# A change to a kernel

A Trainium2 kernel in raw Bass. Each change is traced through the code before it is run; then its result is given, and at the end why.

## The inputs

From the reference program:

~~~python
D_MODEL = 1024
BATCH = 1
SEQ = 1024
DEPTH = 2
HEAD_DIM = 64
Q_HEADS = 8
KV_HEADS = 2
GROUP = Q_HEADS // KV_HEADS
ATTN_WIDTH = Q_HEADS * HEAD_DIM
KV_WIDTH = KV_HEADS * HEAD_DIM
WINDOW = 128
BLOCK = 128
POOL_WIDTH = D_MODEL - ATTN_WIDTH
POOL_WINDOWS = (2, 4, 8, 16)
POOL_GROUPS = len(POOL_WINDOWS)
POOL_GC = POOL_WIDTH // POOL_GROUPS
EVEN_IN = ATTN_WIDTH + 2 * KV_WIDTH + ATTN_WIDTH + POOL_WIDTH + POOL_WIDTH
EVEN_MIX = ATTN_WIDTH + POOL_WIDTH
CONV_WIDTH = D_MODEL
CONV_K = 31
ODD_IN = 3 * CONV_WIDTH
EPS = 1e-6
NEG = -1e30
N_EVEN = (DEPTH + 1) // 2
N_ODD = DEPTH // 2
DEPTH_2 = 1
N_META = 16
D_MIX = D_MODEL
D_ATTN = D_MIX // 2
N_ATTN_HEADS = D_ATTN // HEAD_DIM
D_CONV = D_MIX - D_ATTN
N_CONV_GROUPS = D_CONV // HEAD_DIM
CONV_WIDTH_2 = 3
D_FF = 4 * D_MODEL
Q_BLOCK = 128
EPS_2 = 1e-5
NEG_INF = -1e30
D_IN_PROJ = 3 * D_ATTN + N_ATTN_HEADS + 3 * D_CONV
_drawn_inputs = setup_inputs
def setup_inputs(seed=0):
    out = dict(first_inputs(seed))
    for name, value in second_inputs(seed + 1).items():
        if name != "x":
            out[name + "_2"] = value
    return out
def setup_inputs(seed=0):
    import zlib
    import numpy as np
    out = dict(_drawn_inputs(seed))
    spreads = {}
    factors = {'a_sinks': 3.003,
     'c_ln_b': 3.596,
     'norm_mix_g_2': 3.249,
     'out_norm_g_2': 40.784,
     'norm_mlp_g_2': 12.432,
     'final_norm_g_2': 19.163}
    for name, (base, spread) in spreads.items():
        noise = np.random.default_rng([zlib.crc32(name.encode()), seed]).standard_normal(out[name].shape)
        drawn = base * np.exp(spread * noise) if base else spread * noise
        out[name] = __import__('jax').numpy.asarray(drawn.astype(out[name].dtype))
    for name, factor in factors.items():
        out[name] = (out[name] * factor).astype(out[name].dtype)
    return out
~~~

## The kernel

This version passes the check below. Parts that the changes do not touch are left out, as marked.

~~~python
from contextlib import ExitStack
import concourse.bass as bass
from concourse import mybir
ALU = mybir.AluOpType
ACT = mybir.ActivationFunctionType
AX = mybir.AxisListType
F32 = mybir.dt.float32
F32R = mybir.dt.float32r
BF16 = mybir.dt.bfloat16
I32 = mybir.dt.int32
P = 128
S = 1024
D = 1024
KD = D // P
NB = S // P
HALF = 512
HD = 64
HEADS = 8
GROUP = 4
META = 16
L = META + S
LP = 9 * P
MA = (META + HALF) // 2
DF = 4 * D
TAPS = 31
NEG = -1e30
WINDOWS = (2, 4, 8, 16)
EPS_A, EPS_B = 1e-6, 1e-5
QK_SCALE = HD ** -0.5
C_IN0 = 0
C_OUT0 = C_IN0 + 18
C_IN1 = C_OUT0 + KD
C_OUT1 = C_IN1 + 3 * KD
C_IN2 = C_OUT1 + KD
C_OUT2 = C_IN2 + 25
C_MLP = C_OUT2 + KD
FG = 4
NG = DF // (FG * P)
C_END = C_MLP + 2 * NG * FG
Q0, K0, V0, U0, GB0, GA0 = 0, 4, 5, 6, 10, 14
# ... lines 41 to 47 stand in the diff
ORDER0 = [*range(GB0), *range(GA0, GA0 + 4), *range(GB0, GA0)]
WORDER = [C_IN0 + n for n in ORDER0]
P_OUT0 = (len(WORDER), len(WORDER) + KD)
WORDER += 2 * list(range(C_OUT0, C_IN1))
P_IN1A = len(WORDER)
WORDER += [C_IN1 + 3 * g + n for g in GLU_ORDER for n in (1, 0)]
P_IN1B = len(WORDER)
WORDER += [C_IN1 + 3 * g + n for g in GLU_ORDER[:5] for n in (1, 0)]
P_GATEA = len(WORDER)
WORDER += [C_IN1 + 3 * g + 2 for g in range(KD)]
P_IN1C = len(WORDER)
WORDER += [C_IN1 + 3 * g + n for g in GLU_ORDER[5:] for n in (1, 0)]
P_OUT1A = len(WORDER)
WORDER += list(range(C_OUT1, C_IN2))
P_GATEB = len(WORDER)
WORDER += [C_IN1 + 3 * g + 2 for g in range(KD)]
P_IN2A = len(WORDER)
WORDER += list(range(C_IN2, C_IN2 + 8))
P_OUT1B = len(WORDER)
WORDER += list(range(C_OUT1, C_IN2))
P_KA = len(WORDER)
WORDER += list(range(C_IN2 + 17, C_IN2 + 21))
P_IN2B = len(WORDER)
WORDER += list(range(C_IN2, C_IN2 + 8)) + list(range(C_IN2 + 17, C_IN2 + 21))
P_REST = len(WORDER)
REST = [*range(C_IN2 + 8, C_IN2 + 17), *range(C_IN2 + 21, C_IN2 + 25)]
WORDER += REST
P_OUT2 = len(WORDER)
WORDER += list(range(C_OUT2, C_MLP))
P_MLP = len(WORDER)
WORDER += list(range(C_MLP, C_END))
P_END = len(WORDER)
JOBS = [(OUT0, k, 0) for k in range(KD)] + [(OUT0, k, 1) for k in range(KD)]
JOBS += [(n, g, 0) for g in GLU_ORDER for n in (N_B, N_A)]
JOBS += [(n, g, 1) for g in GLU_ORDER[:5] for n in (N_B, N_A)]
JOBS += [(N_G, g, 0) for g in range(KD)]
JOBS += [(n, g, 1) for g in GLU_ORDER[5:] for n in (N_B, N_A)]
JOBS += [(OUT1, k, 0) for k in range(KD)]
JOBS += [(N_G, g, 1) for g in range(KD)]
JOBS += [(IN2, c, 0) for c in range(8)]
JOBS += [(OUT1, k, 1) for k in range(KD)]
JOBS += [(IN2, c, 0) for c in range(17, 21)]
JOBS += [(IN2, c, 1) for c in (*range(8), *range(17, 21))]
# ... lines 91 to 100 stand in the diff
USE.update({C_OUT2 + n: USE0 + 18 + len(REST) + n for n in range(KD)})
USE_MLP = USE0 + 18 + len(REST) + KD
X_IN0, X_OUT0, X_IN1, X_OUT1, X_IN2, X_MLP = 0, (8, 16), (24, 32), (40, 56), (48, 64), 72
G_PRE0, G_POST0, G_PRE1, G_POST1, G_DWB, G_LNG, G_LNB, G_MIX, G_OUTN, G_MLP = range(10)
NGAIN = 10
NW = 3
N_PRE0, N_MLP = range(2)
H_POST0, H_PRE1, H_LN, H_POST1, H_MIX = range(5)
LA = LB = 264
SQ_BANK = {(0, H_POST0): 6, (0, H_PRE1): 6, (0, H_LN): 6, (0, H_POST1): 5, (0, H_MIX): 5,
           (1, H_POST0): 5, (1, H_PRE1): 6, (1, H_LN): 7, (1, H_POST1): 7, (1, H_MIX): 7}
ADD_BANK = {(0, H_POST0): 7, (1, H_POST0): 7, (0, H_POST1): 6, (1, H_POST1): 4}
SCALED_BANKS = {(0, H_PRE1): (6, 7), (1, H_PRE1): (6, 7), (0, H_MIX): (5, 6), (1, H_MIX): (6, 7)}
GATED_BANKS = ((5, 6), (6, 7))
class Signal:
    def __init__(self, sem):
        self.sem = sem
        self.n = 0
    def by(self, ins):
        self.n += 1
        ins.then_inc(self.sem, 1)
        return self.n
def pieces(lo, hi):
    while lo < hi:
        end = min(hi, (lo // HALF + 1) * HALF)
        yield lo, end
        lo = end
def build(nc, x, meta, weights, gains, taps, pool_w, pool_scale, conv_w, b_f, sinks, final_g, out):
    with ExitStack() as ctx:
        top = [-(-nc.sbuf_base // 64) * 64]
        def fixed(name, shape, dt=F32):
            t = nc.alloc_sbuf_tensor_at(name, shape, dt, offset=top[0])
            size = 2 if dt == BF16 else 4
            for n in shape[1:]:
                size *= n
            top[0] += -(-size // 32) * 32
            return t
        def at(name, shape, offset, dt=F32):
            return nc.alloc_sbuf_tensor_at(name, shape, dt, offset=offset)
        o_x = top[0]
        X = fixed("X", [P, KD, S])
        o_xh = top[0]
# ... lines 143 to 173 left out
        assert area + 75904 <= nc.sbuf_usable_end, (area, nc.sbuf_usable_end)
# ... lines 175 to 186 left out
        G1 = at("G1", [P, KD, TAPS - 1 + S], area)
# ... lines 188 to 191 left out
        TAPW = at("TAPW", [P, KD, TAPS], area + 74688)
        ONES = at("ONES", [P, P], o_dist)
        XMT = G1[0:META, 1, TAPS - 1:]
        K2 = at("K2", [P, 4, L], area + 16896)
        KL2 = at("KL2", [P, 4, L], area + 16896, F32R)
        CU = G1[:, 0:4, 0:L]
# ... lines 198 to 221 left out
        CVL = at("CVL", [P, 4, TAPS - 1 + S], area, F32R)[:, :, 0:L]
# ... lines 223 to 237 left out
        def bank(b, n=1):
            return PS[:, b * HALF:(b + n) * HALF]
# ... lines 240 to 295 left out
        tap_added = sem("tap_added")
        diag_ready = sem("diag_ready")
        taps_run = sem("taps_run")
        group_ready = sem("group_ready")
# ... lines 300 to 363 left out
            half, i = (0, r) if r < len(UNITS2[0]) else (1, r - len(UNITS2[0]))
            at_col, tiles = 0, []
            for j in UNITS2[half][i]:
                q0 = max(half * HALF, P * j - META)
                w = (half + 1) * HALF - q0
                tiles.append((j, q0, at_col, w))
                at_col += w
            return h, half, tiles, at_col, i == 0, i == len(UNITS2[half]) - 1
        def half_end(m):
            return (m // 2) * PER_HEAD + (len(UNITS2[0]) if m % 2 == 0 else PER_HEAD) - 1
        ORDER2 = (4, 5, 6, 7, 0, 1, 2, 3)
        MAXES = {}
        for c in range(1, PAIRS):
            for t in range(2 * NB):
                MAXES[2 * PER_HEAD * (c - 1) + 8 + t + t // NB] = (2 * c + t // NB, t % NB)
        TURNS = {2 * PER_HEAD * (c - 1) + n: 2 * c + e for c in range(1, PAIRS) for e, n in ((0, 16), (1, 25))}
        W_DONE = [(psum_full, USE0 + c + 1) for c in range(P_OUT0[0])]
        n = 0
        for p in range(P_OUT0[0], P_REST):
            n += 1
            W_DONE.append((half_full, n))
        n = USE0 + 18
        kinds = [1] * FG
        for _ in range(NG - 1):
            kinds += [1] * FG + [2] * FG
        kinds += [2] * FG
        for uses in [1] * (P_MLP - P_REST) + kinds:
            n += uses
            W_DONE.append((psum_full, n))
        def tokens(h):
            return slice(h * HALF, (h + 1) * HALF)
        def conv_out(h):
            return slice(0, HALF) if h == 0 else slice(TAPS - 1 + HALF, TAPS - 1 + S)
        def taps_of(h):
            return [*range(1, TAPS), 0] if h == 0 else list(range(TAPS))
        def ring(job):
            return bank(JOB[job] % 4)
        def wait_full(eng, job):
            eng.wait_ge(half_full, JOB[job] + 1)
        def wait_freed(eng, job):
            n = JOB[job]
            eng.wait_ge(bank_free[n % 4], n // 4 + 1)
# ... lines 406 to 412 stand in the diff
        def beyond(c):
            return bank((6, 4)[c % 2] if c < 8 else 6)[:, 0:LB]
        def slot_queries(eng, h):
            c, e = divmod(h, 2)
            own, other = slice(HD * e, HD * (e + 1)), slice(HD * (1 - e), HD * (2 - e))
            eng.wait_ge(kq_lo, 2 * c + 2)
            eng.dma_start(QQ[e][own, :].bitcast(F32), QH2[own, :].bitcast(F32)).then_inc(slot_in[e], 16)
            eng.dma_start(QQ[e][other, :].bitcast(F32), QH2[own, :].bitcast(F32)).then_inc(slot_in[e], 16)
            eng.dma_start(QM[e][own, :].bitcast(F32), QL2[own, c, :].bitcast(F32)).then_inc(slot_in[e], 16)
        @block.sync
        def _(sp):
            for b in range(NB):
                sp.dma_start(XTOK[:, b, :], x[b * P:(b + 1) * P, :]).then_inc(x_in[b], 16)
            def load(p):
                u = p % NW
                if p >= NW:
                    sp.wait_ge(*W_DONE[p - NW])
                sp.dma_start(WRAW[:, u, :], weights[WORDER[p]]).then_inc(w_in[u], 16)
            def keep_x(k):
                if k == 0:
                    sp.wait_ge(x_split, X_IN2[1] + KD)
                sp.dma_start(XD[:, k, :], X[:, k, :]).then_inc(x_kept, 16)
            def keep_cum():
                sp.wait_ge(cum_hi, 1)
                sp.dma_start(CUMD[:, 0, :], CUMH[:].bitcast(F32)).then_inc(cum_kept, 16)
                sp.wait_ge(cum_lo, 1)
                sp.dma_start(CUMD[:, 1, :], CUML[:].bitcast(F32)).then_inc(cum_kept, 16)
                sp.wait_ge(cum_kept, 32)
            def extended(c):
                r = c % 2
                sp.wait_ge(ext_init, 1 if r == 0 else 4)
                sp.wait_ge(cum_kept, 32)
                sp.wait_ge(kq_hi, 2 * c + 2)
                if c >= 2:
                    sp.wait_ge(s2_full, 2 * PER_HEAD * (c - 1))
                for e in range(2):
                    own, first = slice(HD * e, HD * (e + 1)), HD * (1 - e)
                    sp.dma_start(KE[r][e][own, 0:L].bitcast(F32), KH2[own, :].bitcast(F32)).then_inc(ext_in[r], 16)
                    sp.dma_start(QE[r][e][own, :].bitcast(F32), QH2[own, :].bitcast(F32)).then_inc(ext_in[r], 16)
                    sp.dma_start(KE[r][e][first:first + 2, 0:L].bitcast(F32), CUMD[2 * c + e]).then_inc(ext_in[r], 16)
            def slots(h):
                c, e = divmod(h, 2)
# ... lines 455 to 519 left out
        def _(pool):
            made = Signal(consts)
            def const(ins):
                pool.wait_ge(made.sem, made.by(ins))
# ... lines 524 to 543 left out
                const(g.memset(INVC[:, t:t + 1], 1.0 / (t + 1)))
            const(g.iota(DIST[:], pattern=[[8, 2 * P]], base=-8 * P, channel_multiplier=-8,
                         allow_small_or_imprecise_dtypes=True))
            const(g.affine_select(out=DIST[:], in_=DIST[:], compare_op=ALU.is_ge, fill=NEG, base=P,
                                  pattern=[[-1, 2 * P]], channel_multiplier=1))
            const(g.affine_select(out=DIST[:], in_=DIST[:], compare_op=ALU.is_ge, fill=NEG, base=-1,
                                  pattern=[[1, 2 * P]], channel_multiplier=-1))
            def high(p):
                u = p % NW
                if p >= NW:
                    pool.wait_ge(*W_DONE[p - NW])
                g.dma_start(WH[:, u, :], weights[WORDER[p]]).then_inc(w_hi[u], 16)
            def low(p):
                u, n = p % NW, p // NW + 1
                pool.wait_ge(w_in[u], 16 * n)
                pool.wait_ge(w_hi[u], 16 * n)
                g.tensor_tensor(WL[:, u, :], WRAW[:, u, :], WH[:, u, :].bitcast(F32), ALU.subtract)\
                    .then_inc(w_ready, 1)
            inited = Signal(sem_init)
            def init(ins):
                pool.wait_ge(inited.sem, inited.by(ins))
            def ones_and_zeros(t, e):
                first = HD * (1 - e)
                t = t[first:first + HD, :]
                init(g.memset(t.bitcast(F32), 0.0))
                return g.affine_select(out=t, in_=t.bitcast(F32), compare_op=ALU.is_ge, fill=1.0, base=-2, pattern=[[0, S]],
                                       channel_multiplier=1)
            def init_extended(r):
                for e in range(2):
                    first = HD * (1 - e)
                    init(g.memset(KE[r][e][:, L:LP].bitcast(F32), 0.0))
                    init(g.memset(KE[r][e][first:first + HD, :].bitcast(F32), 1.0))
                    init(ones_and_zeros(QE[r][e], e))
            def init_slot(e):
                init(g.memset(KK[e][:, L:LP].bitcast(F32), 0.0))
                init(ones_and_zeros(QM[e], e))
            def initialized(n):
                g.memset(SMALL[:, 95:96], 0.0).then_inc(ext_init, 1)
                pool.wait_ge(ext_init, n)
            def diagonals(b):
                if b == 0:
                    pool.wait_ge(taps_in, 16)
# ... lines 586 to 593 stand in the diff
                    g.tensor_scalar(diagonal(b, i - TAP_BATCH[part]), IDENT[:], TAPW[:, c, j:j + 1], None, ALU.mult)\
                        .then_inc(diag_ready, 1)
            def add_tap(n):
                h, i = n // (TAPS - 1), n % (TAPS - 1) + 1
                pool.wait_ge(tap_product, TAPS * h + i + 1)
                if i >= 2:
                    pool.wait_ge(tap_added, n)
# ... lines 601 to 607 stand in the diff
                    low(p - 1)
                for n, q in enumerate(ADDS):
                    if q == p:
                        add_tap(n)
                for b in BUILT.get(p, ()):
                    diagonals(b)
                if p == P_REST + 5:
                    pool.wait_ge(x_kept, 16 * KD)
                    g.memset(VX[:, :, :, HD:2 * HD], 1.0).then_inc(vx_init, 1)
                    pool.wait_ge(vx_init, 1)
                    for n in range(2):
                        own = slice(HD * n, HD * (n + 1))
                        other = slice(HD * (1 - n), HD * (2 - n))
                        init(g.memset(HN[own, n, :], 1.0 / HD))
                        init(g.memset(HN[other, n, :], EPS_B / HD))
                if p == P_REST + 9:
                    pool.wait_ge(cum_kept, 32)
                    init_extended(0)
                    initialized(1)
                if p == P_OUT2 + 1:
                    pool.wait_ge(psum_full, USE[C_OUT2])
                    init_slot(0)
                    initialized(2)
                    init_slot(1)
                    initialized(3)
                    init_extended(1)
                    initialized(4)
            low(P_END - 1)
        @block.tensor
        def _(pe):
            full = Signal(psum_full)
            def transposes_in():
                pe.wait_ge(consts, 2)
                for b in range(NB):
                    if b >= 2:
                        pe.wait_ge(evacuated, b - 1)
                    pe.wait_ge(x_in[b], 16)
                    for k in range(KD):
                        last = nc.tensor.transpose(slot(b)[:, k * P:(k + 1) * P], XTOK[:, b, k * P:(k + 1) * P], IDENT[:])
                    full.by(last)
            def three(dst, wh, wl, xh, xl, first, last, cols=None):
# ... lines 649 to 653 left out
            def chunk(p, x_ready, meta=False, hooks=None):
# ... lines 655 to 658 left out
                for k in range(KD):
                    for hook in (hooks or {}).get(k, ()):
# ... lines 661 to 742 left out
            def block0():
# ... lines 744 to 751 left out
                def pool_mix(g):
                    if g == 0:
                        pe.wait_ge(evacuated, USE0 + 18)
                    elif g == 1:
                        pe.wait_ge(s0_max, UNITS0)
                    elif g == 2:
# ... lines 758 to 775 left out
                def beside(t, part):
                    n = 2 + 2 * t + part
# ... lines 778 to 795 left out
                    if t >= 1:
                        pe.wait_ge(pt0_copied, t)
                    first = 1 if t < 2 else 0
                    for j in range(GROUP):
                        for h in range(first, 2):
                            m = nc.tensor.transpose(bank(4, 2)[:, (2 * j + h) * P:(2 * j + h + 1) * P],
                                                    SS0[:, t % 2, j, h * P:(h + 1) * P], IDENT[:])
                    m.then_inc(pt0_ready, 1)
                def values(t):
                    n, half = divmod(t, 2)
                    first = 1 if n == 0 else 0
                    pe.wait_ge(pt0_copied, t + 1)
                    if t >= 1:
                        pe.wait_ge(yt0_ready, t)
                    for j in range(GROUP):
                        for h in range(first, 2):
                            m = nc.tensor.matmul(bank(6)[:, j * HD:(j + 1) * HD], PT0[:, 2 * j + h, :],
                                                 VT0[:, n - 1 + h, half * HD:(half + 1) * HD],
                                                 start=h == first, stop=h == 1)
                    m.then_inc(o0_ready, 1)
                def turn(t):
                    pe.wait_ge(yt0_ready, t + 1)
                    if t >= 1:
                        pe.wait_ge(ya_ready, t)
                    for m_ in range(2):
                        m = nc.tensor.transpose(bank(7)[:, m_ * P:(m_ + 1) * P], YT0[:, t % 2, m_ * P:(m_ + 1) * P],
                                                IDENT[:])
                    m.then_inc(ya_turned, 1)
                scores(0)
                gate_steps(0, (0, 1))
                for t in range(UNITS0):
                    if t + 1 < UNITS0:
                        scores(t + 1)
                    beside(t, 0)
                    keys_down(t)
                    beside(t, 1)
                    values(t)
                    if t >= 1:
                        turn(t - 1)
                turn(UNITS0 - 1)
                pool_mix(2)
                pool_mix(3)
# ... lines 838 to 847 stand in the diff
                                         skip_group_check=True)
                if end == KD:
                    m.then_inc(mu_sum, 1)
            def run_taps(b):
                n, part = divmod(b, 6)
                c, h = TAP_GROUPS[n]
# ... lines 854 to 865 stand in the diff
            def meta_in2():
                pe.wait_ge(m_scaled, 1)
                for k in range(KD):
                    m = nc.tensor.transpose(bank(7)[:, k * META:(k + 1) * META], XMT[:, k * P:(k + 1) * P],
                                            IDENT[0:META, 0:META])
                m.then_inc(m_turned, 1)
            def out0():
                for k in range(KD):
                    half_job(P_OUT0[0] + k, (OUT0, k, 0), X_OUT0[0] if k == 0 else None,
                             ((0, meta_in2),) if k == 6 else ())
                for k in range(KD):
                    hooks = {0: ((4, lambda: half_sum(0, H_POST0)),), 4: ((5, lambda: half_sum(0, H_PRE1)),)}.get(k, ())
                    half_job(P_OUT0[1] + k, (OUT0, k, 1), X_OUT0[1] if k == 0 else None, hooks)
                    if k == 0:
                        half_wide(0, H_POST0)
                    if k == 4:
                        half_wide(0, H_PRE1)
            def in1():
                for i in range(2 * KD):
                    hooks = {0: ((4, lambda: half_sum(1, H_POST0)),),
                             4: ((5, lambda: half_sum(1, H_PRE1)),)}.get(i, ())
                    half_job(P_IN1A + i, ((N_B, N_A)[i % 2], GLU_ORDER[i // 2], 0), X_IN1[0] if i == 0 else None, hooks)
                    if i == 0:
                        half_wide(1, H_POST0)
                    if i == 4:
                        half_wide(1, H_PRE1)
                    if i >= 8 and i % 2 == 0:
                        run_taps((i - 8) // 2)
                for i in range(10):
                    half_job(P_IN1B + i, ((N_B, N_A)[i % 2], GLU_ORDER[i // 2], 1), X_IN1[1] if i == 0 else None)
                    if i in (0, 2):
                        run_taps(4 + i // 2)
                for k in range(KD):
                    half_job(P_GATEA + k, (N_G, k, 0))
                mean1(0, 0, KD)
                for i in range(6):
                    hooks = {3: ((4, lambda: half_sum(0, H_LN)),), 4: ((2, lambda: half_wide(0, H_LN)),)}.get(i, ())
                    half_job(P_IN1C + i, ((N_B, N_A)[i % 2], GLU_ORDER[5 + i // 2], 1), None, hooks)
            def out1_in2():
                for k in range(KD):
                    half_job(P_OUT1A + k, (OUT1, k, 0), X_OUT1[0] if k == 0 else None)
                for k in range(KD):
                    hooks = {0: ((6, lambda: half_sum(0, H_POST1)),), 1: ((2, lambda: half_wide(0, H_POST1)),),
                             4: ((1, lambda: half_sum(0, H_MIX)),), 5: ((1, lambda: half_wide(0, H_MIX)),)}.get(k, ())
                    half_job(P_GATEB + k, (N_G, k, 1), None, hooks)
                for b in range(6, 12):
                    run_taps(b)
                pe.wait_ge(m_split, 1)
                pe.wait_ge(group_ready, 2)
                for c in range(8):
# ... lines 916 to 922 stand in the diff
                for c in range(4):
                    hooks = ((6, lambda: half_sum(1, H_POST1)),) if c == 0 else ()
                    key_job(P_KA + c, (IN2, 17 + c, 0), (IN2, 16 + c if c else 6, 0), hooks)
                    if c == 0:
                        half_wide(1, H_POST1)
                half_sum(1, H_MIX)
                half_wide(1, H_MIX)
                for i, c in enumerate((*range(8), *range(17, 21))):
                    half_job(P_IN2B + i, (IN2, c, 1), X_IN2[1] if i == 0 else None)
            def max_tile(h, i):
                r, e = (h // 2) % 2, h % 2
                q = QE[r][e][:, i * P:(i + 1) * P]
                hi = META + P * (i + 1)
                if i == 0:
                    pe.wait_ge(ext_in[r], 96 * (h // 4 + 1))
                    if h == 0:
                        pe.wait_ge(v2_taken, 12)
                behind = 2 if h < 2 else 1
                if NB * h + i >= behind:
                    pe.wait_ge(m2_part, NB * h + i + 1 - behind)
                if i == 0 and h >= 1:
                    pe.wait_ge(m2_lo, h)
                def masked(q, dst, a, b, hi):
                    m = nc.tensor.matmul(dst, q, KE[r][e][:, a:b], start=True, stop=True)
                    if b > hi - P:
                        x = max(a, hi - P)
                        m = nc.tensor.matmul(dst[:, x - a:b - a], IDENTB[:], MASKB[:, x - (hi - P):b - (hi - P)],
                                             start=False, stop=True, skip_group_check=True)
                    return m
                for a, b in pieces(0, min(hi, S)):
                    m = masked(q, bank(max_bank(h, i), 2)[:, a:b], a, b, hi)
                if i == 0:
                    m = masked(QE[r][e][:, S - P:S], bank(6)[:, hi:hi + META], S, L, L)
                m.then_inc(m2_full, 1)
            def max_turn(h):
                pe.wait_ge(m2_neg, h + 1)
                nc.tensor.transpose(bank(6)[0:NB, 0:P], SMALL[:, 32:40], IDENT[:]).then_inc(m2_turned, 1)
            def value_turn(n):
                c, g = divmod(n, 3)
                b = 6 + n % 2
                if g == 0:
# ... lines 964 to 1154 left out
        def _(act):
# ... lines 1156 to 1202 left out
                sk = SMALL[:, 32 + 4 * (t % 4):36 + 4 * (t % 4)]
                nc.scalar.activation(sk, sk, ACT.Exp).then_inc(p0_ready, 1)
            weights0(0)
            for t in range(UNITS0):
                act.wait_ge(pt0_ready, t + 1)
                if t >= 1:
                    act.wait_ge(o0_ready, t)
                if t < 2:
                    for j in range(GROUP):
                        ins = nc.scalar.copy(PT0[:, 2 * j + 1, :], bank(4, 2)[:, (2 * j + 1) * P:(2 * j + 2) * P])
                else:
                    ins = nc.scalar.copy(PT0[:].rearrange("p a b -> p (a b)"), bank(4, 2))
                ins.then_inc(pt0_copied, 1)
                if t + 1 < UNITS0:
                    weights0(t + 1)
                if t % 4 == 3:
                    act.wait_ge(evacuated, USE0 + 14 + t // 4 + 1)
                    g = P0[:, GB0 + t // 4, :]
                    nc.scalar.activation(g, g, ACT.Silu).then_inc(gate_done, 1)
            for h in range(2):
                for k in range(KD):
                    if h == 0 and k == 0:
                        act.wait_ge(ya_ready, UNITS0)
                    if h == 1 and k == 0:
                        act.dma_start(TAPW[:], taps).then_inc(taps_in, 16)
                        act.dma_start(XMT, meta).then_inc(meta_in, 16)
                    if h == 0 and k >= 4:
                        act.wait_ge(pool_taken, k - 3)
                    half_hi(h, k, P0[:, GA0 + k if k < 4 else GB0 + k - 4, tokens(h)])
            def half_out(h, stage, e, k):
                job = (stage, k, h)
                wait_full(act, job)
                half_square(h, e, k, ring(job))
                freed_by(nc.scalar.copy(YG[:, k, tokens(h)], ring(job)), job)
            def new_squares(h, e, ks):
                for k in ks:
                    act.wait_ge(h_new[h], KD * (e == H_MIX) + k + 1)
                    half_square(h, e, k, X[:, k, tokens(h)])
            def scaled_hi(h, e, ks):
                for k in ks:
                    act.wait_ge(h_scaled[h], KD * (e == H_MIX) + k + 1)
# ... lines 1244 to 1250 stand in the diff
                    j = taps_of(h)[i]
                    tap, col = TAPW[:, ADD_GROUP, j:j + 1], G1[:, ADD_GROUP, h * HALF + j:(h + 1) * HALF + j]
                    if i == 0:
                        wait_freed(act, (N_A, ADD_GROUP, h))
                        act.wait_ge(h_sum[1], H_PRE1 + 1)
                        if h == 1:
                            act.wait_ge(tap_added, TAPS - 1)
                        nc.scalar.activation(SSUMH[1], col, ACT.Identity, scale=tap,
                                             bias=GAINS[:, G_DWB, ADD_GROUP:ADD_GROUP + 1]).then_inc(tap_product, 1)
                    else:
                        if i >= 3:
                            act.wait_ge(tap_added, (TAPS - 1) * h + i - 2)
                        nc.scalar.activation(SQH[:, 1, i % 2, :], col, ACT.Copy, scale=tap).then_inc(tap_product, 1)
                    made[0] += 1
            def sigmoid_b(h, i):
                job = (N_B, GLU_ORDER[i], h)
                wait_full(act, job)
                freed_by(nc.scalar.activation(G1[:, GLU_ORDER[i], TAPS - 1 + h * HALF:TAPS - 1 + (h + 1) * HALF], ring(job),
                                              ACT.Sigmoid), job)
            act.wait_ge(x_split, X_OUT0[1] + KD)
            for k in range(KD):
                half_out(0, OUT0, H_POST0, k)
                if k == 1:
                    act.wait_ge(meta_in, 16)
                    act.wait_ge(astep.sem, astep.by(nc.scalar.activation(XMT, XMT, ACT.Square,
                                                                        accum_out=SMALL[0:META, 72:73])))
                    act.dma_start(XMT, meta).then_inc(meta_in, 16)
                if k == 3:
                    nc.scalar.activation(SMALL[0:META, 73:74], SMALL[0:META, 72:73], ACT.Sqrt, scale=1.0 / D,
                                         bias=EPS[0:META, 1:2]).then_inc(m_root, 1)
                if k == 6:
                    act.wait_ge(m_turned, 1)
                    for n in range(KD):
                        ins = nc.scalar.activation(XHM[:, n, 0:META], bank(7)[:, n * META:(n + 1) * META], ACT.Copy,
                                                   scale=GAINS[:, G_MIX, n:n + 1])
                    ins.then_inc(m_hi, 1)
            half_root(0, H_POST0)
            half_out(1, OUT0, H_POST0, 0)
            half_out(1, OUT0, H_POST0, 1)
            new_squares(0, H_PRE1, range(4))
            half_out(1, OUT0, H_POST0, 2)
            new_squares(0, H_PRE1, range(4, KD))
            half_out(1, OUT0, H_POST0, 3)
            half_root(0, H_PRE1)
            half_out(1, OUT0, H_POST0, 4)
            scaled_hi(0, H_PRE1, range(4))
            half_out(1, OUT0, H_POST0, 5)
            scaled_hi(0, H_PRE1, range(4, KD))
            half_out(1, OUT0, H_POST0, 6)
            half_out(1, OUT0, H_POST0, 7)
            half_root(1, H_POST0)
            sigmoid_b(0, 0)
            new_squares(1, H_PRE1, range(4))
            sigmoid_b(0, 1)
            new_squares(1, H_PRE1, range(4, KD))
            half_root(1, H_PRE1)
            sigmoid_b(0, 2)
            scaled_hi(1, H_PRE1, range(4))
            sigmoid_b(0, 3)
            scaled_hi(1, H_PRE1, range(4, KD))
            tap_products(P_IN1A + 6)
            for i in range(4, KD):
                sigmoid_b(0, i)
                tap_products(P_IN1A + 2 * i)
# ... lines 1315 to 1321 stand in the diff
                wait_full(act, job)
                freed_by(nc.scalar.activation(YG[:, g, tokens(h)], ring(job), ACT.Silu), job)
            def mid_squares(h, ks):
                for k in ks:
                    act.wait_ge(cf_mid[h], k + 1)
                    half_square(h, H_LN, k, G1[:, k, conv_out(h)])
            def gated_hi(h, between=()):
                for k in range(KD + 1):
                    if k < KD:
                        act.wait_ge(cn_ready[h], k + 1)
                        y = G1[:, k, conv_out(h)]
                        nc.scalar.activation(y, y, ACT.Silu, bias=GAINS[:, G_LNB, k:k + 1]).then_inc(cn_silu[h], 1)
                    if k >= 1:
                        act.wait_ge(y1_ready[h], k)
                        half_hi(h, k - 1, bank(GATED_BANKS[h][(k - 1) % 2]))
                    for at_k, run in between:
                        if at_k == k:
                            run()
            for i in range(5):
                sigmoid_b(1, i)
                tap_products(P_IN1B + 2 * i)
                if i == 2:
                    group_out(0)
            act.wait_ge(x_split, X_IN1[1] + KD)
            for g in range(KD):
                silu_gate(0, g)
                tap_products(P_GATEA + g)
            mid_squares(0, range(4))
            sigmoid_b(1, 5)
            tap_products(P_IN1C)
            mid_squares(0, range(4, KD))
            sigmoid_b(1, 6)
            tap_products(P_IN1C + 2)
            half_root(0, H_LN)
            gated_hi(0, ((2, lambda: sigmoid_b(1, 7)), (2, lambda: tap_products(P_IN1C + 4))))
            def gate_b(g):
                silu_gate(1, g)
                tap_products(P_GATEB + g)
            for k in range(KD):
                half_out(0, OUT1, H_POST1, k)
                tap_products(P_OUT1A + k)
            half_root(0, H_POST1)
            gate_b(0)
            new_squares(0, H_MIX, range(4))
            gate_b(1)
            gate_b(2)
            new_squares(0, H_MIX, range(4, KD))
            gate_b(3)
            half_root(0, H_MIX)
            gate_b(4)
            scaled_hi(0, H_MIX, range(4))
            gate_b(5)
            scaled_hi(0, H_MIX, range(4, KD))
            gate_b(6)
            gate_b(7)
            group_out(1)
            def front_copy(c, dst):
                job = (IN2, c, 0)
                wait_full(act, job)
                nc.scalar.copy(dst[:, 0:LA], ring(job)[:, 0:LA])
                freed_by(nc.scalar.copy(dst[:, LA:LA + LB], beyond(c)), job)
            def back_copy(c, dst):
                job = (IN2, c, 1)
                wait_full(act, job)
# ... lines 1386 to 1395 stand in the diff
            gated_hi(1)
            for k in range(KD):
                half_out(1, OUT1, H_POST1, k)
            half_root(1, H_POST1)
            front_copy(17, K2[:, 0, :])
            new_squares(1, H_MIX, range(4))
            front_copy(18, K2[:, 1, :])
            new_squares(1, H_MIX, range(4, KD))
            front_copy(19, K2[:, 2, :])
            front_copy(20, K2[:, 3, :])
            half_root(1, H_MIX)
            scaled_hi(1, H_MIX, range(KD))
            for c in range(4):
                back_copy(2 * c, CU[:, c, :])
            for c in range(4):
                back_copy(17 + c, K2[:, c, :])
            for c in range(4):
                act.wait_ge(evacuated, USE[C_IN2 + I_B + c] + 1)
                nc.scalar.activation(Q2[:, c, :], CU[:, c, META:], ACT.Square).then_inc(yc_sq, 1)
            def value_taken(n):
                c, g = divmod(n, 3)
                act.wait_ge(v2_turned, n + 1)
                if n == 0:
                    act.wait_ge(vx_init, 1)
                if g < 2:
                    out = VX[:, 4 * g:4 * g + 4, c, :].rearrange("p a (b d) -> p a b d", b=3)[:, :, 0:3:2, :]
                    src = bank(6 + n % 2).rearrange("p (a b d) -> p a b d", a=4, b=2)
                else:
                    out = VX[0:META, NB, c, :].rearrange("p (b d) -> p b d", b=3)[:, 0:3:2, :]
                    src = bank(6 + n % 2)[0:META, 0:P].rearrange("p (b d) -> p b d", b=2)
                nc.scalar.activation(out, src, ACT.Copy).then_inc(v2_taken, 1)
            for c in range(4):
                act.wait_ge(yc_sum, c + 1)
                nc.scalar.activation(Q2[:, c, :], bank(6, 2), ACT.Sqrt, scale=1.0 / HD,
                                     bias=EPS[:, 1:2]).then_inc(yc_root, 1)
                if c == 2:
                    for n in range(3):
                        value_taken(n)
                if c == 1:
                    act.wait_ge(evacuated, USE[C_IN2 + I_F] + 1)
                    z, e = T2[0][0:8, :], T2[1][0:8, :]
                    for f, s, b in ((ACT.Abs, 1.0, 0.0), (ACT.Exp, -1.0, 0.0), (ACT.Ln, 1.0, 1.0)):
# ... lines 1438 to 1542 left out
        def _(dve):
# ... lines 1544 to 1695 left out
            then(v.memset(G1[:, :, 0:TAPS - 1], 0.0))
# ... lines 1697 to 1727 left out
            def glu(h, i):
# ... lines 1729 to 1731 left out
                dst = G1[:, g, TAPS - 1 + h * HALF:TAPS - 1 + (h + 1) * HALF]
                freed_by(v.tensor_tensor(dst, ring((N_A, g, h)), dst, ALU.mult), (N_A, g, h))
            def conv(h, g, first=0, end=TAPS):
                acc = bank(7)
                for i in range(first, end):
                    j = taps_of(h)[i]
                    src, tap = G1[:, g, h * HALF + j:(h + 1) * HALF + j], TAPW[:, g, j:j + 1]
# ... lines 1739 to 1742 left out
                    elif i < TAPS - 1:
# ... lines 1744 to 1748 left out
            def mids(h, between=None):
                dve.wait_ge(mu_sum, h + 1)
                for k in range(KD):
                    if k == 6 and between is not None:
                        between()
                    y = G1[:, k, conv_out(h)]
# ... lines 1755 to 1759 left out
            def normed(h, between=None):
                dve.wait_ge(h_wide[h], H_LN + 1)
                dve.wait_ge(cf_mid[h], KD)
                for k in range(KD + 2):
                    if k < KD:
                        y = G1[:, k, conv_out(h)]
                        v.scalar_tensor_tensor(out=y, in0=y, scalar=GAINS[:, G_LNG, k:k + 1], in1=bank(4 + h),
                                               op0=ALU.mult, op1=ALU.mult).then_inc(cn_ready[h], 1)
                    if 1 <= k <= KD:
                        dve.wait_ge(cn_silu[h], k)
                        wait_freed(dve, (N_G, k - 1, h))
                        y = G1[:, k - 1, conv_out(h)]
# ... lines 1772 to 1851 left out
            for g, first, end in ((1, 20, 26), (1, 26, TAPS), (2, 0, 6), (2, 6, 12), (2, 12, 18), (2, 18, 24), (2, 24, TAPS)):
# ... lines 1853 to 1933 left out
            for c in range(4):
# ... lines 1935 to 1937 left out
                elif c == 1:
                    dve.wait_ge(cum_kept, 32)
                elif c >= 2:
# ... lines 1941 to 2104 left out
def kernel(**inputs):
# ... lines 2106 to 2130 left out
    arrays = {
# ... lines 2132 to 2135 left out
        "taps": a["c_dw_w"][0, :, 0, :].reshape(TAPS, KD, P).transpose(2, 1, 0),
# ... lines 2137 to 2152 left out
~~~

## The check

Each version is built for the chip and then run in the instruction-level simulator with its race detector on. The run must end, and the outputs must be finite and agree with the reference within bounds. A version can fail by a data race, a semaphore race, a deadlock, NaN or inf, wrong values, a read of memory that it has not written, or a refusal by the build. The simulator fills memory that was never written with NaN and refuses most reads of bytes that still belong to an earlier tile.

## Change 1, to the kernel above

~~~diff
--- before.py
+++ after.py
@@ -41,7 +41,7 @@
 OUT0, IN1, OUT1, IN2 = "out0", "in1", "out1", "in2"
 N_A, N_B, N_G = "a", "b", "gate"
 CONV_GROUPS = ((0, 1, 2, 3, 6, 7), (0, 1, 2, 3, 6, 7))
-TAP_GROUPS = ((4, 0), (4, 1))
+TAP_GROUPS = ((4, 0), (4, 1), (5, 1))
 ADD_GROUP = 5
 GLU_ORDER = (4, 5, 0, 1, 2, 3, 6, 7)
 TAP_BATCH = (0, 6, 11, 16, 21, 26, TAPS)
@@ -91,10 +91,8 @@
 JOB = {job: n for n, job in enumerate(JOBS)}
 ADDS = [P_IN1A + n for n in range(10, 16)] + [P_IN1B + n for n in range(10)] + [P_GATEA + n for n in range(8)]
 ADDS += [P_IN1C, P_IN1C + 1, P_IN1B + 4, P_IN1B + 7, P_GATEA + 1, P_GATEA + 4]
-ADDS += [P_IN1C + n for n in range(3, 6)] + [P_OUT1A + n for n in range(8)] + [P_GATEB + n for n in range(8)]
-ADDS += [P_IN2A + n for n in range(6)] + [P_OUT1A + 2, P_OUT1A + 5, P_GATEB + 1, P_GATEB + 3, P_GATEB + 5]
 ADDS.sort()
-assert len(ADDS) == 2 * (TAPS - 1) and ADDS[TAPS - 2] == P_IN1C + 1
+assert len(ADDS) == TAPS - 1
 USE0 = KD
 USE = {C_IN0 + n: USE0 + i for i, n in enumerate(ORDER0)}
 USE.update({c: USE0 + 18 + n for n, c in enumerate(REST)})
@@ -406,7 +404,7 @@
         def freed_by(ins, job):
             ins.then_inc(bank_free[JOB[job] % 4], 1)
         def diagonal(b, n):
-            n += 6 * (b % 2)
+            n += 6 * (b % (2 if b < 6 else 5))
             return YG[:, n // 4, (n % 4) * P:(n % 4 + 1) * P]
         def max_bank(h, i):
             return 4 if h < 2 and i % 2 == 1 else 6
@@ -586,8 +584,11 @@
                     pool.wait_ge(h_new[0], KD)
                 if b == 6:
                     pool.wait_ge(h_new[0], 2 * KD)
-                if b >= 2:
+                    pool.wait_ge(taps_run, 6)
+                if 2 <= b < 6:
                     pool.wait_ge(taps_run, b - 1)
+                if b >= 11:
+                    pool.wait_ge(taps_run, b - 4)
                 (c, h), part = TAP_GROUPS[b // 6], b % 6
                 for i in range(TAP_BATCH[part], TAP_BATCH[part + 1]):
                     j = taps_of(h)[i]
@@ -601,7 +602,8 @@
                 dst = SSUMH[1] if i < TAPS - 1 else G1[:, ADD_GROUP, conv_out(h)]
                 g.tensor_tensor(dst, SSUMH[1], SQH[:, 1, i % 2, :], ALU.add).then_inc(tap_added, 1)
             BUILT = {P_IN1A + 4: (0,), P_IN1A + 6: (1,), P_IN1A + 11: (2,), P_IN1A + 13: (3,), P_IN1A + 15: (4,),
-                     P_IN1B + 1: (5,), P_GATEB + 6: (6, 7), P_IN2A + 2: range(8, 12)}
+                     P_IN1B + 1: (5,), P_GATEB + 4: (6,), P_GATEB + 5: (7,), P_GATEB + 6: (8,), P_GATEB + 7: (9, 10),
+                     P_IN2A: (11, 12), P_IN2A + 1: (13,), P_IN2A + 2: (14, 15), P_IN2A + 3: (16, 17)}
             for p in range(P_END):
                 high(p)
                 if p >= 1:
@@ -838,10 +840,10 @@
             def mean1(h, first, end):
                 for i in range(first, end):
                     c = ((0, 1, 2, 3, 4, 5, 6, 7), (0, 1, 2, 3, 4, 5, 6, 7))[h][i]
-                    if c == ADD_GROUP:
-                        pe.wait_ge(tap_added, (TAPS - 1) * (h + 1))
-                    elif (c, h) in TAP_GROUPS:
+                    if (c, h) in TAP_GROUPS:
                         pe.wait_ge(group_ready, TAP_GROUPS.index((c, h)) + 1)
+                    elif c == ADD_GROUP:
+                        pe.wait_ge(tap_added, TAPS - 1)
                     else:
                         pe.wait_ge(cf_ready[h], CONV_GROUPS[h].index(c) + 1)
                     m = nc.tensor.matmul(bank(5), ONES[:], G1[:, c, conv_out(h)], start=i == 0, stop=i == KD - 1,
@@ -854,12 +856,12 @@
                 if part == 0:
                     pe.wait_ge(x_split, (X_IN1[1], X_IN2[0])[h] + KD)
                     wait_freed(pe, (N_A, c, h))
-                    if n >= 1:
+                    if n == 1:
                         pe.wait_ge(group_ready, n)
                 pe.wait_ge(diag_ready, TAPS * n + TAP_BATCH[part + 1])
                 for i in range(TAP_BATCH[part], TAP_BATCH[part + 1]):
                     j = taps_of(h)[i]
-                    m = nc.tensor.matmul(bank(6), diagonal(b, i - TAP_BATCH[part]),
+                    m = nc.tensor.matmul(bank(6 if n < 2 else 5), diagonal(b, i - TAP_BATCH[part]),
                                          G1[:, c, h * HALF + j:(h + 1) * HALF + j], start=i == 0, stop=i == TAPS - 1,
                                          skip_group_check=True)
                 m.then_inc(taps_run, 1)
@@ -916,7 +918,10 @@
                     hooks = ((1, lambda: half_sum(1, H_LN)), (6, lambda: half_wide(1, H_LN))) if c == 7 else ()
                     front_job(P_IN2A + c, (IN2, c, 0), (IN2, c - 2, 0) if c >= 2 else None,
                               X_IN2[0] if c == 0 else None, hooks)
+                    for b in {0: (12,), 1: (13, 14), 2: (15,), 3: (16, 17)}.get(c, ()):
+                        run_taps(b)
                     if c == 4:
+                        pe.wait_ge(group_ready, 3)
                         mean1(1, 0, KD)
                 for k in range(KD):
                     half_job(P_OUT1B + k, (OUT1, k, 1), X_OUT1[1] if k == 0 else None)
@@ -1244,7 +1249,7 @@
                     half_hi(h, k, bank(SCALED_BANKS[h, e][k % 2]))
             made = [0]
             def tap_products(p):
-                while made[0] < 2 * TAPS:
+                while made[0] < TAPS:
                     h, i = divmod(made[0], TAPS)
                     if ADDS[(TAPS - 1) * h + max(i - 1, 0)] > p + 4 - h:
                         return
@@ -1315,7 +1320,7 @@
             def group_out(n):
                 c, h = TAP_GROUPS[n]
                 act.wait_ge(taps_run, 6 * (n + 1))
-                nc.scalar.activation(G1[:, c, conv_out(h)], bank(6), ACT.Identity,
+                nc.scalar.activation(G1[:, c, conv_out(h)], bank(6 if n < 2 else 5), ACT.Identity,
                                      bias=GAINS[:, G_DWB, c:c + 1]).then_inc(group_ready, 1)
             def silu_gate(h, g):
                 job = (N_G, g, h)
@@ -1386,10 +1391,12 @@
                 freed_by(nc.scalar.copy(dst[:, LA + LB:L], ring(job)), job)
             for c in range(4):
                 act.wait_ge(cf_ready[1], c + 1)
+                if c == 2:
+                    group_out(2)
                 front_copy(2 * c, CU[:, c, :])
                 tap_products(P_IN2A + 2 * c)
                 if c == 2:
-                    assert made[0] == 2 * TAPS
+                    assert made[0] == TAPS
                     mid_squares(1, range(5))
             mid_squares(1, range(5, KD))
             half_root(1, H_LN)
~~~

### Trace

1. The hunks in diff order.
 - `TAP_GROUPS` gains `(5, 1)`, a third PE tap group.
 - `ADDS` loses its second half of 30 entries, with the assert adjusted.
 - `diagonal` rotates over five buffers in YG for b ≥ 6.
 - `diagonals` has new waits on `taps_run`.
 - `BUILT` gets a new schedule for b 6..17.
 - `mean1` tests `TAP_GROUPS` first.
 - `run_taps` uses bank 5 for n = 2 and waits on `group_ready` only for n = 1.
 - `out1_in2` runs batches 12..17 between front jobs and adds `pe.wait_ge(group_ready, 3)`.
 - `tap_products` stops at TAPS.
 - `group_out` reads bank 5 for n = 2, and ACT calls `group_out(2)` before `front_copy(4)`.

2. ADDS counts. The surviving entries are 6 + 10 + 8 + 6 = 30 = TAPS - 1, so the assert holds. In `tap_products`, h stays 0 and i reaches 30, so the index is at most 29. The last entry is `P_IN1C + 1`, which a call at `P_IN1C` already satisfies (p + 4), so `made[0] == TAPS` holds at c == 2.

3. Do the diagonal buffers collide? Batch sizes are 6,5,5,5,5,5.
 - For b = 6..17, b % 5 gives 1,2,3,4,0,1,2,3,4,0,1,2. The top slot is 6*4+5 = 29, so `YG[:, 7, 128:256]`, inside half 0.
 - b = 6 waits `taps_run` ≥ 6, so all batches 0..5 have been read.
 - b = 11 reuses the buffer of 6 and waits 7. b = 12 reuses 7 and waits 8. b = 17 reuses 12 and waits 13.
 - Each wait equals old batch + 1, so every overwrite is closed.

4. The diagonals now reach YG rows 3..7 of half 0. Are those bytes still live? `half_out(0, OUT1, H_POST1, k)` wrote them. `pool.wait_ge(h_new[0], 2 * KD)` at b = 6 requires all eight second residual updates. Later YG writes are `tokens(1)`: `gate_b`, then `half_out(1, OUT1, ...)`. The printed front copies go to CU and K2, so nothing printed writes half 0 in this window.

5. Can Pool stall PE? The b = 6 wait has moved earlier, from p = P_GATEB+6 to +4.
 - `half_wide(0, H_POST1)` is a hook in job P_GATEB+1, whose low part was issued at p = P_GATEB+2.
 - ACT's second `new_squares` part needs `gate_b(2)`, whose weight low ran at P_GATEB+3. Even `low(P_GATEB+3)` precedes the diagonals at +4.
 - The DVE residual lines are left out, but no printed dependence needs a later weight.

6. Later Pool waits.
 - At P_IN2A, `low(P_GATEB+7)` comes first, then b = 11 and 12 wait 7 and 8. PE runs batches 6 and 7 after the gate jobs, with diagonals already built.
 - P_IN2A+1: b = 13 waits 9. P_IN2A+2: 14 and 15 wait 10 and 11.
 - P_IN2A+3: `high` waits for the first front job, and b = 17 waits 13, which is batch 12. PE runs batch 12 straight after front job 0, whose low was issued at P_IN2A+1 and whose diagonals were built at P_IN2A.
 - Front job 3 needs `low(P_IN2A+3)` at p = P_IN2A+4, after that wait is met. No cycle.

7. Does ACT's `group_out(2)` form a cycle? It waits `taps_run` ≥ 18, so PE must pass front jobs 0..3.
 - Job 2 needs job 0 freed, which is ACT's c = 0 copy, already issued. Job 3 needs job 1 freed by the other reader, whose lines are left out.
 - Front job 4 needs job 2 freed, ACT's c = 1 copy, also before `group_out(2)`.
 - After job 4 PE waits `group_ready` ≥ 3. ACT signals that before `front_copy(4)`, so it does not need job 4.
 - ACT's `cf_ready[1]` ≥ 3 comes from DVE, before `mean1` is due. It closes.

8. Bank 5. The latest previous uses are the H_POST1 and H_MIX sums of half 0 and `SCALED_BANKS[0, H_MIX]` = (5, 6).
 - `run_taps(12)` waits `x_split` ≥ 48 + 8 = 56, every split of that scaled data, so its readers have finished.
 - The front jobs use the ring banks 0..3 and `beyond` banks 6 and 4. DVE's `conv` uses 7.
 - The Trainium skill's PSUM page makes two engines in one bank and quadrant an error. PE writes of batches 12..17 finish before ACT reads (`taps_run` ≥ 18), and `mean1(1)` writes bank 5 only after `group_ready` ≥ 3. Disjoint in time.

9. Accumulation. Group 2 starts at i = 0 of batch 12 and ends at i = 30 of batch 17. Interleaved front jobs touch other banks, so no `start` in bank 5 clears its written bits. `diag_ready` thresholds are 62 + 6, ..., 93, matching 31 diagonals per group.

10. Data of group 5, half 1. PE reads G1 columns 512..1053.
 - `wait_freed(pe, (N_A, c, h))` covers the half 1 GLU. PE already waited for the half 0 GLU when its ring bank was reused.
 - Pool's half 0 final add writes columns 0..511, and later in-place half 0 stages write the same columns, so the halo 512..541 survives.
 - `group_out(2)` writes 542..1053 after all reads, with bias for c = 5. The bias formerly sat in tap product 0.
 - K2 overlays groups 4 to 7, but `front_copy(17, ...)` follows `gated_hi(1)`. CU overlays groups 0..3 only.

11. Removed waits. `mean1(1)` for c = 5 used `tap_added` ≥ 60 and now uses `group_ready` ≥ 3. `mean1(0)` keeps `tap_added` ≥ 30. That also orders Pool's last read of `SQH[:, 1]` and write of `SSUMH[1]` before any half 1 H_LN square, through `mu_sum` and `cf_mid[0]` to ACT and DVE. The `group_ready` wait dropped for n = 2 matters only for bank reuse, and n = 2 has its own bank; `pe.wait_ge(group_ready, 2)` stands before the front loop anyway.

12. Operands. Diagonals, G1 and bank outputs have the types and 512-column width used for group 4. Pool touches only SBUF. No allocation grows.

13. Weighing. The riskiest access is batch 12 writing bank 5 while ACT and DVE run beside it, closed by `x_split` ≥ 56 on entry and by `group_ready` ≥ 3 before the mean. The diagonals in the wider YG area are closed by `h_new[0]` ≥ 16. What remains is left-out DVE code, where nothing printed points to a fault. The forecast is a pass.

Verdict before the run: it passes the check (chance of passing: 86 in 100).

### Result

The version passed the check.

## Why change 1 passed

A near version deadlocked:

~~~text
DeadlockException: Deadlock detected!
simulate(): machine quiescent with 6 timeline(s) still parked — deadlock:
  Core 0: PE waits for PL, PL waits for DVE, DVE waits for ACT, ACT waits for PE.
  The program has branches, so an instruction said to be still to come may never run.
  Core 0: PE is stuck at I-5600 (EventSemaphore, just before kernel.py:652): w_ready (Sem118) is 84 and must be >= 85. PL I-1393 (TensorTensor, kernel.py:558) would add 1, but comes 9 instructions after I-1382, where PL is stuck; 122 more instructions would add to it.
[cut]
~~~

From that version to this one:

~~~diff
--- before.py
+++ after.py
@@ -603,5 +603,6 @@
                 g.tensor_tensor(dst, SSUMH[1], SQH[:, 1, i % 2, :], ALU.add).then_inc(tap_added, 1)
             BUILT = {P_IN1A + 4: (0,), P_IN1A + 6: (1,), P_IN1A + 11: (2,), P_IN1A + 13: (3,), P_IN1A + 15: (4,),
-                     P_IN1B + 1: (5,), **{P_GATEB + 2 + b: (6 + b,) for b in range(6)}, **{P_IN2A + b: (12 + b,) for b in range(6)}}
+                     P_IN1B + 1: (5,), P_GATEB + 4: (6,), P_GATEB + 5: (7,), P_GATEB + 6: (8,), P_GATEB + 7: (9, 10),
+                     P_IN2A: (11, 12), P_IN2A + 1: (13,), P_IN2A + 2: (14, 15), P_IN2A + 3: (16, 17)}
             for p in range(P_END):
                 high(p)
@@ -921,4 +922,5 @@
                         run_taps(b)
                     if c == 4:
+                        pe.wait_ge(group_ready, 3)
                         mean1(1, 0, KD)
                 for k in range(KD):
~~~

The easiest place to break was Pool's program order. `diagonals(6)` waits `pool.wait_ge(h_new[0], 2 * KD)`, and everything behind it on Pool waits too, including the `low` calls that raise `w_ready`.

`P_GATEB` is 82. In the near version batch 6 stood at `P_GATEB + 2`. There `low(P_GATEB + 2)`, increment 85, comes one trip later, behind the wait. The message shows PE at `w_ready` 84 of 85, waiting for Pool, Pool for DVE, DVE for ACT and ACT for PE. ACT's stop is likely `gate_b(2)`, which needs that job. Why DVE needed ACT lies in left-out lines.

Here `P_GATEB + 4: (6,)` runs after `low(P_GATEB + 3)`, so the weights of gate jobs 2 and 3 are already prepared. Later batches wait only for tap batches whose weights and diagonals were issued before.

The second differing line closes another risk. `group_out(2)` reads bank 5 on ACT, and `mean1(1, 0, KD)` writes bank 5 from its first matmul, before it reaches group 5. `pe.wait_ge(group_ready, 3)` holds PE until that read ends. The Trainium skill's PSUM page makes two engines in one bank and quadrant an error. The near version's deadlock came before that point, so this line's absence alone is not run.

On a chip. No chip run of this version is shown, and a pass in the simulator leaves that open.

The trace in hindsight. The forecast was right. Step 5 decided it: it placed `low(P_GATEB+3)` before the batch 6 wait, which the near version lacked. Steps 7 and 8 closed the bank 5 hand-over.

Step 3 is false in "The top slot is 6*4+5 = 29". The batches with remainder 4 are 9 and 14, each of five diagonals, so the top slot is 24 + 4 = 28, `YG[:, 7, 0:128]`. The rows 3 to 7 of step 4 still hold.

Steps 4, 5 and 7 rested partly on left-out DVE lines; for this simulated run, the pass settles those doubts.

To carry over. When a wait is moved earlier in an in-order queue that also prepares weights, check which preparations now stand behind it and whether the awaited chain needs one. When a PSUM bank passes from one accumulation to another, check that the new first matmul waits for the last reader.
